# A change to a kernel

A Trainium2 kernel in raw Bass. Each change is traced through the code before it is run; then its result is given, and at the end why.

## The inputs

From the reference program:

~~~python
D_MODEL = 1024
BATCH = 1
SEQ = 1024
DEPTH = 2
N_ATTN_HEADS = 8
HEAD_DIM = 64
ATTN_WIDTH = N_ATTN_HEADS * HEAD_DIM
CONV_CHANNELS = D_MODEL - ATTN_WIDTH
MIX_WIDTH = ATTN_WIDTH + CONV_CHANNELS
IN_PROJ_WIDTH = 3 * ATTN_WIDTH + 2 * CONV_CHANNELS
CONV_WIDTH = 31
DILATED_PATTERNS = ((128, 1), (512, 4), (2048, 16))
MAX_DILATION = 16
BLOCK = 128
ROPE_THETA = 10000.0
D_FF = 2816
FFN_CONV_WIDTH = 3
EPS = 1e-6
NEG_INF = -1e30
POS_OFFSET_MAX = 4096
kernel_name = "hybrid_dilated_attn_conformer_convffn"
_drawn_inputs = setup_inputs
def setup_inputs(seed: int = 0) -> dict:
    key = jax.random.key(seed)
    ks = jax.random.split(key, 18)
    f32 = jnp.float32
    nrm = lambda k, shape, scale: jax.random.normal(k, shape, f32) * scale
    x = jax.random.normal(ks[0], (BATCH, SEQ, D_MODEL), f32)
    offsets = jax.random.randint(ks[1], (BATCH, 1), 0, POS_OFFSET_MAX, dtype=jnp.int32)
    positions = (offsets + jnp.arange(SEQ, dtype=jnp.int32)[None, :]).astype(jnp.int32)
    return {
        "x": x,
        "positions": positions,
        "mix_norm_gain": 1.0 + nrm(ks[2], (DEPTH, D_MODEL), 0.02),
        "w_in": nrm(ks[3], (DEPTH, D_MODEL, IN_PROJ_WIDTH), D_MODEL ** -0.5),
        "q_norm_gain": 1.0 + nrm(ks[4], (DEPTH, HEAD_DIM), 0.02),
        "k_norm_gain": 1.0 + nrm(ks[5], (DEPTH, HEAD_DIM), 0.02),
        "conv_dw_kernel": nrm(ks[6], (DEPTH, CONV_WIDTH, CONV_CHANNELS), CONV_WIDTH ** -0.5),
        "conv_dw_bias": nrm(ks[7], (DEPTH, CONV_CHANNELS), 0.02),
        "conv_ln_gain": 1.0 + nrm(ks[8], (DEPTH, CONV_CHANNELS), 0.02),
        "conv_ln_bias": nrm(ks[9], (DEPTH, CONV_CHANNELS), 0.02),
        "w_out": nrm(ks[10], (DEPTH, MIX_WIDTH, D_MODEL), MIX_WIDTH ** -0.5),
        "ffn_norm_gain": 1.0 + nrm(ks[11], (DEPTH, D_MODEL), 0.02),
        "w_up": nrm(ks[12], (DEPTH, D_MODEL, 2 * D_FF), D_MODEL ** -0.5),
        "ffn_dw_kernel": nrm(ks[13], (DEPTH, FFN_CONV_WIDTH, 2 * D_FF), FFN_CONV_WIDTH ** -0.5),
        "ffn_dw_bias": nrm(ks[14], (DEPTH, 2 * D_FF), 0.02),
        "w_down": nrm(ks[15], (DEPTH, D_FF, D_MODEL), D_FF ** -0.5),
    }
def setup_inputs(seed=0):
    import zlib
    import numpy as np
    out = dict(_drawn_inputs(seed))
    spreads = {}
    factors = {'mix_norm_gain': 3.887,
     'q_norm_gain': 8.0,
     'k_norm_gain': 8.0,
     'conv_ln_gain': 4.141,
     'conv_ln_bias': 4.359,
     'ffn_norm_gain': 2.908,
     'ffn_dw_bias': 2.895}
    for name, (base, spread) in spreads.items():
        noise = np.random.default_rng([zlib.crc32(name.encode()), seed]).standard_normal(out[name].shape)
        drawn = base * np.exp(spread * noise) if base else spread * noise
        out[name] = __import__('jax').numpy.asarray(drawn.astype(out[name].dtype))
    for name, factor in factors.items():
        out[name] = (out[name] * factor).astype(out[name].dtype)
    return out
~~~

## The kernel

This version passes the check below. Parts that the changes do not touch are left out, as marked.

~~~python
from contextlib import ExitStack
import numpy as np
import concourse.bass as bass
import concourse.mybir as mybir
F32 = mybir.dt.float32
F32R = mybir.dt.float32r
I32 = mybir.dt.int32
ALU = mybir.AluOpType
ACT = mybir.ActivationFunctionType
AX = mybir.AxisListType
P = 128
D_MODEL = 1024
SEQ = 1024
DEPTH = 2
HEADS = 8
HEAD_DIM = 64
ATTN = HEADS * HEAD_DIM
CONV_CH = D_MODEL - ATTN
TAPS = 31
PATTERNS = ((128, 1), (512, 4), (2048, 16))
ROPE_THETA = 10000.0
D_FF = 2816
FFN_TAPS = 3
EPS = 1e-6
NEG = -1e30
SCALE = HEAD_DIM ** -0.5
KT = D_MODEL // P
TB = SEQ // P
BANK = 512
CT = CONV_CH // P
PAIRS = HEADS // 2
HALF = HEAD_DIM // 2
HPT = P // HALF
QKG = 2 * HEADS // HPT
FT = D_FF // P
GROUPS = FT // 2
U_CONV, U_QK, U_V = 0, 2, 2 * CT + 2 * QKG
U_OUT = U_V + PAIRS
U_FFN = U_OUT + KT
UNITS = U_FFN + 3 * FT
M_PROJ, M_SCORE = 0, U_OUT
M_OUT = M_SCORE + HEADS * TB
M_UP = M_OUT + 2 * KT
MM = M_UP + 2 * FT
STAT_B = 2 + QKG + 2
SMALL = 2 + QKG + 1
B_QK, B_MEAN, B_LN, B_NORM2 = 1, 1 + QKG, 2 + QKG, 3 + QKG
S_QK, S_LN, S_NORM2 = 1, 1 + QKG, 2 + QKG
SQ_ADDS = KT // 2 - 1
QK_STORES = 16 * 4 * HPT * QKG
TURN_HEADS = 4
TURNS = HEADS // TURN_HEADS
STEPS = TURN_HEADS * TB
DOWN = GROUPS * KT
X_UPD = 2 * KT + DOWN
C_PAR = TAPS + 3
F_PAR = FFN_TAPS + 1
assert CT == QKG
TAPS_OWN, TAPS_NEXT, TAPS_LATE, TAPS_ATTN = range(1, 9), range(9, 18), range(18, 20), range(20, TAPS)
TAPS_AT = (0, 1, 1, 1, 1, 1, 0, 1)
assert TURN_HEADS * sum(TAPS_AT) >= CT // TURNS * len(TAPS_ATTN)
def turn_schedule():
    fills = []
    for n in range(STEPS + 6):
        if 2 <= n < STEPS + 2:
            qb = (n - 2) % TB
            for a in range(0, qb + 1, 4):
                fills.append((n, "p", n - 2, a, min(a + 4, qb + 1)))
        if n >= 21 and (n - 21) % (2 * TB) == 0:
            for half in range(2):
                fills.append((n, "o", (n - 21) // (2 * TB), half, None))
    return fills
FILLS = turn_schedule()
PT_TURN = len(FILLS)
assert PT_TURN % 2 == 0
LAST_FILL = [max(i for i, f in enumerate(FILLS) if f[1] == "p" and f[2] == n) for n in range(STEPS)]
def reduction_parts():
    rest, parts = 2 * np.pi, []
    for bits in (8, 8, 12):
        e = np.floor(np.log2(rest)) + 1 - bits
        part = float(np.floor(rest / 2.0 ** e) * 2.0 ** e)
        parts.append(part)
        rest -= part
    return parts + [float(np.float32(rest))]
def trunk(nc, xT, positions, weights, gains, qk_gains, conv_par, ffn_par, inv_freq, mask, outT):
    ctx = ExitStack()
    with ctx:
        def sb(name, shape, dt=F32, to=ctx):
            return to.enter_context(nc.sbuf_tensor(name, shape, dt))
        def sem(name):
            return ctx.enter_context(nc.semaphore(name))
# ... lines 92 to 94 left out
        w_raw = [sb(f"w_raw{i}", [P, 1024]) for i in range(2)]
        w_hi = [sb(f"w_hi{i}", [P, 1024], F32R) for i in range(2)]
        w_lo = [sb(f"w_lo{i}", [P, 1024], F32R) for i in range(2)]
        cos = sb("cos", [P, SEQ])
        sin = sb("sin", [P, SEQ])
        logcount = sb("logcount", [P, SEQ])
        rinv = sb("rinv", [P, SEQ])
        ident = sb("ident", [P, P])
        ones = sb("ones", [P, P])
        headsum = sb("headsum", [P, HPT])
        neghalf = sb("neghalf", [P, 1])
        gain = sb("gain", [P, DEPTH * 2, KT])
        qkg = sb("qkg", [P, DEPTH * QKG, 2])
        cpar = sb("cpar", [P, DEPTH * CT, C_PAR])
        fpar = sb("fpar", [P, DEPTH * 2 * FT, F_PAR])
        small = sb("small", [P, TB * HPT])
        row_sum = small[:, 0:2 * TB].rearrange("p (h b) -> p h b", h=2)
        row_rec = small[:, 2 * TB:3 * TB]
        neg_max = small[:, 3 * TB:3 * TB + 4]
        freq = small[:, 3 * TB + 4:3 * TB + 5]
        eps_ms = sb("eps_ms", [P, TB])
        mixer = ExitStack()
        y = sb("y", [P, CT, SEQ], to=mixer)
        u_pad = sb("u_pad", [P, CT, TAPS - 1 + SEQ], to=mixer)
        squares1 = [y[:, c, :] for c in range(CT)] + [u_pad[:, c, 0:SEQ] for c in range(CT)]
        proj = ExitStack()
        m2 = sb("m2", [P, SEQ], to=proj); m4 = sb("m4", [P, SEQ], to=proj)
        o1 = sb("o1", [P, SEQ], to=proj); o2 = sb("o2", [P, SEQ], to=proj)
        tg = sb("tg", [P, SEQ], to=proj); ta = sb("ta", [P, SEQ], to=proj)
        sa = sb("sa", [P, SEQ], to=proj); sb_ = sb("sb_", [P, SEQ], to=proj)
        v_raw = (o1, ta, tg, ta)
        proj.close()
        attn = ExitStack()
        q_st = [sb("q_st", [P, SEQ], F32R, to=attn)[:], x_hi[:, PAIRS, :]]
        k_hh = [sb("k_hh", [P, SEQ], F32R, to=attn)[:], x_hi[:, PAIRS + 1, :]]
        k_ll = [sb("k_ll", [P, SEQ], F32R, to=attn)[:], x_hi[:, PAIRS + 2, :]]
        sc = [sb(f"sc{i}", [P, SEQ], to=attn) for i in range(3)]
        pT = [sb(f"pT{i}", [P, TB, P], to=attn) for i in range(2)]
        vp = [x_lo[:, PAIRS + i, :].bitcast(F32).rearrange("p (b c) -> p b c", b=TB) for i in range(2)]
        attn.close()
        mixer.close()
        ug = sb("ug", [P, FFN_TAPS - 1 + SEQ]); uv = sb("uv", [P, FFN_TAPS - 1 + SEQ])
        cg = sb("cg", [P, SEQ]); cv = sb("cv", [P, SEQ])
        sq = [sb(f"sq{i}", [P, SEQ])[:] for i in range(2)]
        squares2 = [cg[:], cv[:], sq[0], sq[1], ug[:, 2:], uv[:, 2:], cv[:], sq[0]]
        assert GROUPS % 2
        h_odd = [sb(f"h_{part}_odd", [P, 2, SEQ], F32R) for part in ("hi", "lo")]
        h_even = [sb(f"h_{part}_even", [P, 2, SEQ], F32R) for part in ("hi", "lo")]
        h_hi, h_lo = zip(h_even, h_odd)
        w_hi.append(sb("w_hi2", [P, 1024], F32R))
        w_lo.append(sb("w_lo2", [P, 1024], F32R))
        mm = [ctx.enter_context(nc.psum_tensor(f"mm{i}", [P, 2 * BANK], F32)) for i in range(2)]
        aux = [ctx.enter_context(nc.psum_tensor(f"aux{i}", [P, 2 * BANK], F32)) for i in range(2)]
        stat_b, stat_s = aux
        o_nat = rinv[:].rearrange("p (b c) -> p b c", b=TB)
        qk_scratch = nc.dram_tensor("qk_scratch", (2 * HEADS, 2, 2, HALF, SEQ), F32, kind="Internal").ap()
        v_scratch = nc.dram_tensor("v_scratch", (PAIRS, P, TB, P), F32, kind="Internal").ap()
        const_loaded = sem("const_loaded")
        positions_loaded = sem("positions_loaded")
        params_loaded = sem("params_loaded")
        x_loaded = [sem(f"x_loaded{t}") for t in range(KT)]
        raw_loaded = [sem(f"raw_loaded{i}") for i in range(2)]
        w_hi_ready = sem("w_hi_ready")
        weights_split = sem("weights_split")
        consts_ready = sem("consts_ready")
        rope_reduced = sem("rope_reduced"); rope_sin = sem("rope_sin"); rope_full = sem("rope_full")
        rope_ready = sem("rope_ready")
        mm_full = sem("mm_full")
        mm_read = sem("mm_read")
        statb_full = sem("statb_full"); statb_read = sem("statb_read")
        small_full = sem("small_full"); small_read = sem("small_read")
        pow_done = sem("pow_done")
        widened = sem("widened")
# ... lines 168 to 194 left out
        N_PARAMS = 4
        quarter = SEQ // HPT
        def at(l, per_layer, base, step=0, i=0):
            return l * per_layer + i * step + base
        def up_unit(g, n):
            return n if g == 0 else 6 * g - 2 + n
        def down_unit(g):
            return 8 + 6 * g if g < GROUPS - 1 else 3 * FT - 2
        def raw_count(l, base, step=0, i=0):
            return (l * (UNITS // 2) + i * (step // 2) + (base // 2 + 1)) * 16
        def plain(eng):
            eng.sem_inc(waits_passed, 1)
        block = ctx.enter_context(nc.Block())
        @block.sync
        def _(sp):
# ... lines 210 to 217 left out
            with sp.Fori(0, DEPTH) as l:
                def load(slot, base, step=0, i=0):
                    sp.wait_ge(weights_split, at(l, UNITS, base + 1, step, i))
                    sp.dma_start(w_raw[slot][:], weights[l, i * step + base]).then_inc(raw_loaded[slot], 16)
                def load_pair(base, step=0, i=0):
                    load(0, base, step, i)
                    load(1, base + 1, step, i)
                def store_qk(g):
                    for part, tiles, done in ((0, (m2, m4), qk_hi), (1, (o1, o2), qk_lo)):
                        for n, o in enumerate(tiles):
                            sp.wait_ge(done, at(l, 2 * QKG, 1 + n, 2, g))
                            for h in range(HPT):
                                sp.dma_start(qk_scratch[g * HPT + h, part, n],
                                             o[h * HALF:(h + 1) * HALF, :]).then_inc(qk_stored, 16)
                def load_head(b, h):
                    def rows(which, *part):
                        src = qk_scratch[(which * HEADS + h,) + part]
                        return src.rearrange("n d s -> (n d) s" if part else "a n d s -> (a n d) s")
                    sp.dma_start(q_st[b].bitcast(F32), rows(0)).then_inc(head_loaded[b], 16)
                    for half in (slice(0, HEAD_DIM), slice(HEAD_DIM, P)):
                        sp.dma_start(k_hh[b][half, :].bitcast(F32), rows(1, 0)).then_inc(head_loaded[b], 16)
                        sp.dma_start(k_ll[b][half, :].bitcast(F32), rows(1, 1)).then_inc(head_loaded[b], 16)
                def load_v(b, pair):
                    sp.dma_start(vp[b], v_scratch[pair]).then_inc(v_loaded[b], 16)
# ... lines 242 to 248 left out
                def store_v(t):
                    sp.wait_ge(v_turned, at(l, PAIRS, t + 1))
                    sp.dma_start(v_scratch[t], (sb_ if t % 2 else sa)[:].rearrange("p (b c) -> p b c", b=TB)
                                 ).then_inc(v_stored[t], 16)
# ... lines 253 to 288 left out
        def _(pe):
            pe.wait_ge(consts_ready, 3)
            pe.wait_ge(rope_sin, 2)
            for acc, src in ((mm[0], o1), (mm[1], o2)):
                for c in range(HPT):
                    last = pe.matmul(acc[:, c * quarter:(c + 1) * quarter], ta[:, c * P:(c + 1) * P],
                                     src[:, 0:quarter], start=True, stop=True)
            last.then_inc(rope_full, 1)
            pe.wait_ge(rope_ready, 2)
            plain(pe)
            def split_product(acc, w, operand, start, stop):
                wh, wl = w
                xh, xl = operand
                last = None
                for n, (a, b) in enumerate(((wh, xh), (wh, xl), (wl, xh))):
                    for half in range(2):
                        cols = slice(half * BANK, (half + 1) * BANK)
                        last = pe.matmul(acc[:, cols], a, b[:, cols], start=start and n == 0, stop=stop and n == 2)
                return last
            with pe.Fori(0, DEPTH) as l:
                def unit(slot, buf, ubase, mbase, ustep=0, mstep=0, i=0, norm=None, midway={}):
                    pe.wait_ge(weights_split, at(l, UNITS, ubase + 3, ustep, i))
                    pe.wait_ge(mm_read, at(l, MM, mbase + 1, mstep, i))
                    for k in range(KT):
                        cols = slice(k * P, (k + 1) * P)
                        if norm is not None:
                            pe.wait_ge(x_split, at(l, 2 * KT, norm * KT + k + 1))
                        if k in midway:
                            midway[k]()
                        last = split_product(mm[buf], (w_hi[slot][:, cols], w_lo[slot][:, cols]),
                                             (x_hi[:, k, :], x_lo[:, k, :]), k == 0, k == KT - 1)
                    last.then_inc(mm_full, 1)
                def sums(sources, rhs, n, s0, step=0, i=0):
                    pe.wait_ge(small_read, at(l, SMALL, s0 + 1, step, i))
                    for b in range(TB):
                        for src in sources:
                            last = pe.matmul(stat_s[:, b * n:(b + 1) * n], src[:, b * P:(b + 1) * P], rhs,
                                             start=src is sources[0], stop=src is sources[-1])
                    last.then_inc(small_full, 1)
                def spread(wide, s0, b0, step=0, i=0):
                    pe.wait_ge(widened, at(l, SMALL, s0 + 1, step, i))
                    pe.wait_ge(statb_read, at(l, STAT_B, b0 + 1, step, i))
                    for b in range(TB):
                        last = pe.matmul(stat_b[:, b * P:(b + 1) * P], wide[:, b * P:(b + 1) * P], ident[:],
                                         start=True, stop=True)
                    last.then_inc(statb_full, 1)
                def norm_sums(squares, norm, s0):
                    pe.wait_ge(sq_added, at(l, 2 * SQ_ADDS, (norm + 1) * SQ_ADDS))
                    pe.wait_ge(sq_added2, at(l, 2, norm + 1))
                    sums((squares[0], squares[KT // 2]), ones[:, 0:1], 1, s0)
# ... lines 339 to 356 left out
                def turn_v(t):
                    pe.wait_ge(v_ready, at(l, PAIRS, t + 1))
                    if t == 0:
                        pe.wait_ge(small_read, at(l, SMALL, S_LN + 1))
                    else:
                        pe.wait_ge(v_turned, at(l, PAIRS, t))
                    src = v_raw[t]
                    for b in range(TB):
                        last = pe.transpose(stat_s[:, b * P:(b + 1) * P], src[:, b * P:(b + 1) * P], ident[:])
                    last.then_inc(v_turn_full, 1)
                turn_v(0)
                unit(0, 0, U_V + 2, U_V + 2)
# ... lines 369 to 375 left out
                with pe.Fori(0, TURNS) as i:
                    def scores(n):
# ... lines 378 to 384 left out
                        for a in range(0, keys, BANK):
                            z = min(a + BANK, keys)
                            for k in (k_hh, k_ll):
                                last = pe.matmul(mm[n % 2][:, a:z], q_st[b][:, qb * P:(qb + 1) * P], k[b][:, a:z],
                                                 start=k is k_hh, stop=k is k_ll)
                        last.then_inc(mm_full, 1)
                    def turn(f):
                        n, kind, which, a, z = FILLS[f]
# ... lines 393 to 402 left out
                        for c, block_ in enumerate(blocks):
                            last = pe.transpose(bank[:, c * P:(c + 1) * P], block_, ident[:])
                        last.then_inc(pt_full, 1)
                    def attend(n):
                        h, qb = n // TB, n % TB
# ... lines 408 to 416 left out
                        for kb in range(qb + 1):
                            last = pe.matmul(out, pT[n % 2][:, kb, :], vp[b][:, kb, hh * HEAD_DIM:(hh + 1) * HEAD_DIM],
                                             start=kb == 0, stop=kb == qb)
                        last.then_inc(step_done, 1)
                    for n in range(STEPS + 6):
                        if n < STEPS:
                            scores(n)
                        for f in range(PT_TURN):
                            if FILLS[f][0] == n and FILLS[f][1] == "p":
                                turn(f)
                        if 3 <= n < STEPS + 3:
                            attend(n - 3)
                        for f in range(PT_TURN):
                            if FILLS[f][0] == n and FILLS[f][1] == "o":
                                turn(f)
                def out_unit(u, k0, midway=None):
                    pe.wait_ge(weights_split, at(l, UNITS, U_OUT + u + 3))
                    for b in range(2):
                        if midway and b:
                            midway()
                        pe.wait_ge(mm_read, at(l, MM, M_OUT + 2 * u + b + 1))
                        for k in range(4):
                            cols = slice((b * 4 + k) * P, (b * 4 + k + 1) * P)
                            last = split_product(mm[b], (w_hi[u % 2][:, cols], w_lo[u % 2][:, cols]),
                                                 (x_hi[:, k0 + k, :], x_lo[:, k0 + k, :]), k == 0, k == 3)
                        last.then_inc(mm_full, 1)
                pe.wait_ge(conv_y, at(l, CT, CT))
                for half in range(2):
                    cols = slice(half * BANK, (half + 1) * BANK)
                    pe.wait_ge(pt_read[half], at(l, TURNS * PT_TURN // 2, TURNS * PT_TURN // 2 + 1))
                    for c in range(CT):
                        last = pe.matmul(stat_b[:, cols], ones[:], y[:, c, cols], start=c == 0, stop=c == CT - 1)
                last.then_inc(statb_full, 1)
                pe.wait_ge(o_split, at(l, 2 * PAIRS, 2 * PAIRS))
                out_unit(0, 0)
                def ln_sums():
                    pe.wait_ge(ln_added, at(l, CT - 1, CT - 1))
                    pe.wait_ge(o_read, at(l, HEADS, HEADS + 2))
                    sums((tg[:],), ones[:, 0:1], 1, S_LN)
                out_unit(1, 0, midway=ln_sums)
                out_unit(2, 0, midway=lambda: spread(sb_, S_LN, B_LN))
                out_unit(3, 0)
                pe.wait_ge(mix_conv, at(l, CT, CT))
                for u in range(4, 8):
                    out_unit(u, 4)
                def up(g, n, j=0, **more):
                    unit(up_unit(g, n) % 3, n % 2, U_FFN + up_unit(g, n), M_UP + 4 * g + n, 12, 8, j, **more)
                def down(g, j=0):
                    f = down_unit(g)
                    pe.wait_ge(weights_split, at(l, UNITS, U_FFN + f + 4, 12, j))
                    pe.wait_ge(hidden_ready, at(l, FT, 2 * g + 3, 4, j))
                    for m in range(KT):
                        pe.wait_ge(down_read, at(l, DOWN, g * KT + m + 1, 2 * KT, j))
                        cols = slice(m * P, (m + 1) * P)
                        for k in range(2):
                            s = (f + k) % 3
                            last = split_product(aux[m % 2], (w_hi[s][:, cols], w_lo[s][:, cols]),
                                                 (h_hi[g % 2][:, k, :], h_lo[g % 2][:, k, :]), k == 0, k == 1)
                        last.then_inc(down_full, 1)
                up(0, 0, norm=1)
                up(0, 1, midway={2: lambda: norm_sums(squares2, 1, S_NORM2),
                                 6: lambda: spread(cv, S_NORM2, B_NORM2)})
                up(0, 2)
                up(0, 3)
                pe.wait_ge(statb_read, at(l, STAT_B, B_NORM2 + 2))
                pe.wait_ge(small_read, at(l, SMALL, S_NORM2 + 2))
                plain(pe)
                with pe.Fori(0, GROUPS // 2) as j:
                    for g in (1, 2):
                        for n in range(4):
                            up(g, n, j)
                        down(g - 1, j)
                down(GROUPS - 1)
        @block.scalar
        def _(act):
            act.sem_inc(statb_read, 1)
            act.sem_inc(small_read, 1)
# ... lines 494 to 500 left out
            act.wait_ge(const_loaded, 16)
            plain(act)
            with act.Fori(0, DEPTH) as l:
                def hi(slot, base, step=0, i=0):
                    raw = base % 2
                    act.wait_ge(raw_loaded[raw], raw_count(l, base, step, i))
                    act.activation(w_hi[slot][:], w_raw[raw][:], ACT.Copy).then_inc(w_hi_ready, 1)
                def unit_done(mbase, mstep=0, i=0):
                    act.wait_ge(mm_full, at(l, MM, mbase + 1, mstep, i))
                def small_mean(width, s0, count, step=0, i=0, eps=EPS):
                    act.wait_ge(small_full, at(l, SMALL, s0 + 1, step, i))
                    if s0 == 0:
                        act.activation(eps_ms[:], stat_s[:, 0:width], ACT.Copy, bias=EPS * EPS, scale=EPS / count)
                    act.activation(small[:, 0:width], stat_s[:, 0:width], ACT.Copy, bias=eps,
                                   scale=1.0 / count).then_inc(small_read, 1)
                def widen(wide, n, s0, step=0, i=0):
                    act.wait_ge(pow_done, at(l, SMALL, s0 + 1, step, i))
                    act.activation(wide[:].rearrange("p (g w) -> p g w", g=TB * n),
                                   small[:, 0:TB * n].unsqueeze(2).broadcast_to([P, TB * n, P // n]),
                                   ACT.Copy).then_inc(widened, 1)
                def split_x(norm, t, updates):
                    act.wait_ge(x_updated, at(l, X_UPD, updates + t + 1))
                    act.activation(x_hi[:, t, :], x[:, t, :], ACT.Copy, scale=gain[:, l * 2 + norm, t:t + 1]
                                   ).then_inc(x_hi_ready, 1)
                def square(norm, t, squares):
                    if t >= KT - 2:
                        act.wait_ge(sq_added, at(l, 2 * SQ_ADDS, norm * SQ_ADDS + t - KT + 3))
                    act.activation(squares[t], x[:, t, :], ACT.Square).then_inc(x_sq, 1)
# ... lines 529 to 534 left out
                def read_rinv(b0):
                    act.wait_ge(statb_full, at(l, STAT_B, b0 + 1))
                    act.activation(rinv[:], stat_b[:], ACT.Copy).then_inc(statb_read, 1)
                def conv_gate(c):
                    act.wait_ge(gate_pre, at(l, CT, 1, 1, c))
                    act.activation(o2[:], o2[:], ACT.Sigmoid).then_inc(gate_sig, 1)
                def conv_first_tap(c):
                    act.wait_ge(conv_u, at(l, CT, 1, 1, c))
                    act.activation(y[:, c, :], u_pad[:, c, 0:SEQ], ACT.Identity, bias=cpar[:, l * CT + c, TAPS:TAPS + 1],
                                   scale=cpar[:, l * CT + c, 0:1]).then_inc(conv_first, 1)
                def qk_read(half, mbase, i=0):
                    unit_done(mbase + half, 4, i)
                    act.activation((ta, tg)[half][:], mm[half][:], ACT.Copy)
                    act.activation((sa, sb_)[half][:], mm[half][:], ACT.Square).then_inc(qk_copied, 1)
                    hi(half, mbase + half + 2, 4, i)
                def qk_norm(i):
                    small_mean(TB * HPT, S_QK, HEAD_DIM, 1, i, eps=0.0)
                    widen(sb_, HPT, S_QK, 1, i)
                def qk_split(i):
                    for n, (m, o) in enumerate(((m2, o1), (m4, o2))):
                        act.wait_ge(qk_roped, at(l, 2 * QKG, 1 + n, 2, i))
                        act.activation(m[:].bitcast(F32R), o[:], ACT.Copy).then_inc(qk_hi, 1)
# ... lines 557 to 579 left out
                def read_turned_v(t):
                    act.wait_ge(v_turn_full, at(l, PAIRS, t + 1))
                    if t >= 2:
                        act.wait_ge(v_stored[t - 2], at(l, 16, 16))
                    act.activation((sb_ if t % 2 else sa)[:], stat_s[:], ACT.Copy).then_inc(v_turned, 1)
                unit_done(U_V)
                hi(0, U_V + 2)
# ... lines 587 to 599 left out
                    def exps(n):
                        h, qb = n // TB, n % TB
                        s = sc[n % 3][:, 0:(qb + 1) * P]
                        act.wait_ge(mm_read, at(l, MM, M_SCORE + n + 3, STEPS, i))
                        if qb == 0:
                            act.wait_ge(o_read, at(l, HEADS, h + 1, TURN_HEADS, i))
                        act.activation(s, s, ACT.Exp, bias=neg_max[:, n % 4:n % 4 + 1], scale=-1.0,
                                       accum_out=row_sum[:, h % 2, qb:qb + 1]).then_inc(exp_done, 1)
                    def read_turn(f):
                        n, kind, which, a, z = FILLS[f]
                        act.wait_ge(pt_full, at(l, TURNS * PT_TURN, f + 1, PT_TURN, i))
                        bank = stat_b[:, f % 2 * BANK:(f % 2 + 1) * BANK]
                        if kind == "p":
                            if which >= 2:
                                act.wait_ge(step_done, at(l, HEADS * TB, which - 1, STEPS, i))
                            act.activation(pT[which % 2][:, a:z, :], bank[:, 0:(z - a) * P].rearrange(
                                "p (k q) -> p k q", q=P), ACT.Copy).then_inc(pt_read[f % 2], 1)
                        else:
                            act.activation(x_hi[:, i * 2 + which, a * BANK:(a + 1) * BANK], bank, ACT.Copy
                                           ).then_inc(o_hi, 1)
# ... lines 620 to 628 left out
                def out_done(u):
                    unit_done(M_OUT + 2 * u + 1)
                    hi(u % 2, U_OUT + u + 2)
# ... lines 632 to 655 left out
                unit_done(M_OUT + 13)
                hi(0, U_FFN)
                unit_done(M_OUT + 15)
                for t in range(4, KT):
                    split_x(1, t, 2 * KT)
                hi(1, U_FFN + 1)
                for t in range(4, KT):
                    square(1, t, squares2)
                hi(2, U_FFN + 2)
                small_mean(TB, S_NORM2, D_MODEL)
                widen(cv, 1, S_NORM2)
                read_rinv(B_NORM2)
                def up(g, n, j=0, ahead=True):
                    f, q, t = up_unit(g, n), 4 * g + n, 2 * g + n // 2
                    unit_done(M_UP + q, 8, j)
                    if ahead:
                        hi(f % 3, U_FFN + f + 3, 12, j)
                    u, c = ((ug, cg), (uv, cv))[n % 2]
                    act.wait_ge(mm_read, at(l, MM, M_UP + q + 3, 8, j))
                    if n % 2:
                        act.wait_ge(hidden_ready, at(l, FT, t + 1, 4, j))
                    par = fpar[:, l * 2 * FT + q + j * 8, :]
                    act.activation(c[:], u[:, 2:2 + SEQ], ACT.Identity, bias=par[:, 3:4], scale=par[:, 2:3]
                                   ).then_inc(tap_first, 1)
                    act.wait_ge(taps_done, at(l, 2 * FT, q + 1, 8, j))
                    if n % 2 == 0:
                        act.activation(cg[:], cg[:], ACT.Silu).then_inc(gate_ready, 1)
                    else:
                        act.wait_ge(hidden_f32, at(l, FT, t + 1, 4, j))
                        act.activation(h_hi[g % 2][:, n // 2, :], cv[:], ACT.Copy).then_inc(hidden_hi, 1)
                for n in range(4):
                    up(0, n, ahead=n < 3)
                with act.Fori(0, GROUPS // 2) as j:
                    for g in (1, 2):
                        f = up_unit(g, 0)
                        hi((f - 1) % 3, U_FFN + f + 2, 12, j)
                        for n in range(4):
                            up(g, n, j)
                        act.wait_ge(down_full, at(l, DOWN, g * KT, 2 * KT, j))
                        hi((f + 4) % 3, U_FFN + f + 7, 12, j)
        @block.vector
        def _(dve):
            dve.sem_inc(weights_split, 2)
            dve.sem_inc(mm_read, 2)
            dve.sem_inc(down_read, 2)
            dve.sem_inc(o_read, 2)
            dve.sem_inc(hidden_ready, 1)
            dve.sem_inc(qk_stored, 16)
            dve.sem_inc(pt_read[1], 1)
            dve.memset(ones[:], 1.0)
            dve.memset(neghalf[:], -0.5)
            dve.memset(headsum[:], 0.0)
            dve.drain()
            for h in range(HPT):
                dve.memset(headsum[h * HALF:(h + 1) * HALF, h:h + 1], 1.0)
            dve.drain().then_inc(consts_ready, 1)
            dve.wait_ge(positions_loaded, 16 * (HPT + 1))
            ang, turns = (t[:, 0:quarter] for t in (sb_, m2))
            dve.tensor_copy(ang, sa[:, 0:quarter].bitcast(I32))
            dve.drain()
            dve.tensor_scalar(ang, ang, freq, None, ALU.mult)
            dve.drain()
            for dst, shift in ((o1[:, 0:quarter], 0.0), (o2[:, 0:quarter], 0.25)):
# ... lines 719 to 724 left out
                src = ang
                for part in reduction_parts():
                    dve.scalar_tensor_tensor(dst, turns, -part, src, ALU.mult, ALU.add)
                    dve.drain()
                    src = dst
# ... lines 730 to 738 left out
            dve.wait_ge(const_loaded, 16)
            plain(dve)
            with dve.Fori(0, DEPTH) as l:
                def lo(slot, base, step=0, i=0):
                    dve.wait_ge(w_hi_ready, at(l, UNITS, base + 1, step, i))
                    dve.tensor_tensor(w_lo[slot][:], w_raw[base % 2][:], w_hi[slot][:].bitcast(F32),
                                      ALU.subtract).then_inc(weights_split, 1)
                def split_x(norm, t):
                    dve.wait_ge(x_hi_ready, at(l, 2 * KT, norm * KT + t + 1))
                    dve.scalar_tensor_tensor(x_lo[:, t, :], x[:, t, :], gain[:, l * 2 + norm, t:t + 1],
                                             x_hi[:, t, :].bitcast(F32), ALU.mult, ALU.subtract).then_inc(x_split, 1)
                def scaled(dst, buf, mbase, mstep=0, i=0):
                    dve.wait_ge(mm_full, at(l, MM, mbase + 1, mstep, i))
                    dve.tensor_tensor(dst, mm[buf][:], rinv[:], ALU.mult).then_inc(mm_read, 1)
                def add_square(t, squares, norm):
                    dve.wait_ge(x_sq, at(l, 2 * KT, norm * KT + t + 1))
                    add = dve.tensor_tensor(squares[KT // 2], squares[KT // 2], squares[t], ALU.add)
                    if t == KT - 1:
                        add.then_inc(sq_added2, 1)
                    dve.drain()
# ... lines 759 to 766 left out
                def taps(c, which):
                    for j in which:
                        dve.scalar_tensor_tensor(y[:, c, :], u_pad[:, c, j:j + SEQ], cpar[:, l * CT + c, j:j + 1],
                                                 y[:, c, :], ALU.mult, ALU.add)
                        dve.drain()
                def conv_value(c, mbase, i=0):
                    scaled(u_pad[:, c, TAPS - 1:], 0, mbase, 4, i)
                    lo(0, mbase + 2, 4, i)
                def conv_gate(c, mbase, i=0):
                    dve.wait_ge(qk_stored, at(l, QK_STORES, 16, QK_STORES // QKG, i))
                    scaled(o2[:], 1, mbase, 4, i)
                    dve.drain().then_inc(gate_pre, 1)
                    lo(1, mbase + 2, 4, i)
                def conv_gated(c):
                    dve.wait_ge(gate_sig, at(l, CT, 1, 1, c))
                    dve.tensor_tensor(u_pad[:, c, TAPS - 1:], u_pad[:, c, TAPS - 1:], o2[:], ALU.mult
                                      ).then_inc(conv_u, 1)
                    dve.drain()
                def qk_read(mbase, i=0, between=None):
                    dve.wait_ge(qk_copied, at(l, 2 * QKG, mbase // 2, 2, i))
                    dve.sem_inc(mm_read, 1)
                    lo(0, mbase + 2, 4, i)
                    between()
                    dve.wait_ge(qk_copied, at(l, 2 * QKG, mbase // 2 + 1, 2, i))
                    dve.sem_inc(mm_read, 1)
                    lo(1, mbase + 3, 4, i)
                def qk_norm(i):
                    dve.wait_ge(statb_full, at(l, STAT_B, 2, 1, i))
                    dve.scalar_tensor_tensor(ta[:], ta[:], qkg[:, l * QKG + i, 0:1], stat_b[:], ALU.mult, ALU.mult)
                    dve.scalar_tensor_tensor(tg[:], tg[:], qkg[:, l * QKG + i, 1:2], stat_b[:], ALU.mult,
                                             ALU.mult).then_inc(statb_read, 1)
                    dve.drain().then_inc(qk_normed, 1)
                def qk_rope(i, read_v=None):
                    dve.wait_ge(qk_stored, at(l, QK_STORES, 16, QK_STORES // QKG, i))
                    dve.tensor_tensor(o1[:], ta[:], cos[:], ALU.mult)
                    dve.tensor_tensor(o2[:], tg[:], cos[:], ALU.mult)
                    dve.drain()
                    dve.wait_ge(qk_sin, at(l, 2 * QKG, 2, 2, i))
                    if read_v:
                        read_v()
                    dve.tensor_tensor(o1[:], o1[:], m2[:], ALU.subtract).then_inc(qk_roped, 1)
                    dve.tensor_tensor(o2[:], o2[:], m4[:], ALU.add).then_inc(qk_roped, 1)
                    dve.drain()
                def qk_split(i):
                    for n, (m, o) in enumerate(((m2, o1), (m4, o2))):
                        dve.wait_ge(qk_hi, at(l, 2 * QKG, 1 + n, 2, i))
                        dve.tensor_tensor(o[:].bitcast(F32R), o[:], m[:], ALU.subtract).then_inc(qk_lo, 1)
# ... lines 814 to 835 left out
                def v_read(t):
                    scaled(v_raw[t][:], t % 2, U_V + t)
                    dve.drain().then_inc(v_ready, 1)
# ... lines 839 to 858 left out
                    def add_mask(n):
                        keys = (n % TB + 1) * P
                        dve.wait_ge(mm_full, at(l, MM, M_SCORE + n + 1, STEPS, i))
                        if n >= 3:
                            dve.wait_ge(pt_full, at(l, TURNS * PT_TURN, LAST_FILL[n - 3] + 1, PT_TURN, i))
                        plain(dve)
                        dve.tensor_tensor_reduce(sc[n % 3][:, 0:keys], mm[n % 2][:, 0:keys],
                                                 logcount[:, SEQ - keys:SEQ], -SCALE, 3e38, ALU.add, ALU.min,
                                                 neg_max[:, n % 4:n % 4 + 1]).then_inc(mm_read, 1)
                    def read_turn(f):
                        n, kind, which, a, z = FILLS[f]
                        if kind == "p":
                            return
                        bank = stat_b[:, f % 2 * BANK:(f % 2 + 1) * BANK]
                        dve.wait_ge(o_hi, at(l, 2 * PAIRS, 2 * which + a + 1, 4, i))
                        out = (slice(None), i * 2 + which, slice(a * BANK, (a + 1) * BANK))
                        dve.tensor_tensor(x_lo[out], bank, x_hi[out].bitcast(F32), ALU.subtract
                                          ).then_inc(pt_read[f % 2], 1)
                        dve.drain().then_inc(o_split, 1)
                    def read_out(h):
                        hh = h % 2
                        dve.wait_ge(step_done, at(l, HEADS * TB, (h + 1) * TB, STEPS, i))
                        dve.reciprocal(row_rec, row_sum[:, hh, :])
                        dve.drain()
                        dve.tensor_tensor(o_nat[:, :, hh * HEAD_DIM:(hh + 1) * HEAD_DIM],
                                          stat_s[:, hh * BANK:(hh + 1) * BANK].rearrange("p (b c) -> p b c", b=TB),
                                          row_rec.unsqueeze(2).broadcast_to([P, TB, HEAD_DIM]),
                                          ALU.mult).then_inc(o_read, 1)
# ... lines 887 to 902 left out
                def add_to_x(m, buf, full, read, fbase, per, fstep=0, i=0, tile=None):
                    dve.wait_ge(full, at(l, per, fbase + 1, fstep, i))
                    t = x[:, m if tile is None else tile, :]
                    dve.tensor_tensor(t, t, buf[:], ALU.add).then_inc(read, 1)
                    dve.drain().then_inc(x_updated, 1)
                def out_add(u):
                    for b in range(2):
                        add_to_x(u % 4 * 2 + b, mm[b], mm_full, mm_read, M_OUT + 2 * u + b, MM)
# ... lines 911 to 927 left out
                for u in range(3, 6):
                    out_add(u)
                    lo(u % 2, U_OUT + 2 + u)
                for t in range(4):
                    split_x(1, t)
                out_add(6)
                lo(0, U_FFN)
                out_add(7)
                for t in range(4, KT):
                    split_x(1, t)
                lo(1, U_FFN + 1)
                for t in range(5, KT):
                    add_square(t, squares2, 1)
                lo(2, U_FFN + 2)
                dve.memset(ug[:, 0:FFN_TAPS - 1], 0.0)
                dve.memset(uv[:, 0:FFN_TAPS - 1], 0.0)
                dve.drain()
                dve.wait_ge(statb_read, at(l, STAT_B, B_NORM2 + 2))
                def up(g, n, j=0, ahead=True, between=()):
                    f, q, t = up_unit(g, n), 4 * g + n, 2 * g + n // 2
                    between = list(between)
                    def other_work():
                        if between:
                            between.pop(0)()
                    u, c = ((ug, cg), (uv, cv))[n % 2]
                    par = fpar[:, l * 2 * FT + q + j * 8, :]
                    scaled(u[:, 2:2 + SEQ], n % 2, M_UP + q, 8, j)
                    if ahead:
                        lo(f % 3, U_FFN + f + 3, 12, j)
                    dve.drain()
                    other_work()
                    dve.wait_ge(tap_first, at(l, 2 * FT, q + 1, 8, j))
                    dve.scalar_tensor_tensor(c[:], u[:, 1:1 + SEQ], par[:, 1:2], c[:], ALU.mult, ALU.add)
                    dve.drain()
                    other_work()
                    dve.scalar_tensor_tensor(c[:], u[:, 0:SEQ], par[:, 0:1], c[:], ALU.mult, ALU.add
                                             ).then_inc(taps_done, 1)
                    dve.drain()
                    if n % 2:
                        other_work()
                        dve.wait_ge(gate_ready, at(l, FT, t + 1, 4, j))
                        dve.tensor_tensor(cv[:], cv[:], cg[:], ALU.mult).then_inc(hidden_f32, 1)
                        dve.drain()
                        other_work()
                        dve.wait_ge(hidden_hi, at(l, FT, t + 1, 4, j))
                        dve.tensor_tensor(h_lo[g % 2][:, n // 2, :], cv[:], h_hi[g % 2][:, n // 2, :].bitcast(F32),
                                          ALU.subtract).then_inc(hidden_ready, 1)
                    assert not between
                def down(g, m, j=0):
                    return lambda: add_to_x(m, aux[m % 2], down_full, down_read, g * KT + m, DOWN, 2 * KT, j)
                for n in range(4):
                    up(0, n, ahead=n < 3)
                with dve.Fori(0, GROUPS // 2) as j:
                    for g in (1, 2):
                        f = up_unit(g, 0)
                        lo((f - 1) % 3, U_FFN + f + 2, 12, j)
                        for n in range(3):
                            up(g, n, j)
                        up(g, 3, j, between=[down(g - 1, m, j) for m in range(4)])
                        for m in range(4, KT):
                            down(g - 1, m, j)()
                        lo((f + 4) % 3, U_FFN + f + 7, 12, j)
                for m in range(KT):
                    down(GROUPS - 1, m)()
        @block.gpsimd
        def _(pool):
            pool.memset(ident[:], 0.0)
            pool.drain()
            pool.affine_select(out=ident[:], in_=ident[:], compare_op=ALU.not_equal, fill=1.0, base=0,
                               pattern=[[-1, P]], channel_multiplier=1)
            pool.drain().then_inc(consts_ready, 1)
            pool.tensor_copy(ta[:, 0:HPT * P].rearrange("p (c h f) -> p c h f", c=HPT, h=HPT),
                             ident[:].rearrange("p (c f) -> p c f", c=HPT).unsqueeze(2).broadcast_to(
                                 [P, HPT, HPT, HALF]))
            pool.drain().then_inc(consts_ready, 1)
            for t in range(KT):
                pool.wait_ge(x_loaded[t], 16)
                pool.sem_inc(x_updated, 1)
            pool.wait_ge(consts_ready, 3)
            pool.wait_ge(rope_ready, 2)
            plain(pool)
            with pool.Fori(0, DEPTH) as l:
                def rsqrt(width, s0, step=0, i=0):
                    pool.wait_ge(small_read, at(l, SMALL, s0 + 2, step, i))
                    pool.tensor_tensor(small[:, 0:width], small[:, 0:width], neghalf[:].broadcast_to([P, width]),
                                       ALU.pow).then_inc(pow_done, 1)
                def add_squares(squares, norm):
                    for t in range(1, KT // 2):
                        pool.wait_ge(x_sq, at(l, 2 * KT, norm * KT + t + 1))
                        pool.tensor_tensor(squares[0], squares[0], squares[t], ALU.add).then_inc(sq_added, 1)
                        pool.drain()
                add_squares(squares1, 0)
                rsqrt(TB, 0)
                with pool.Fori(0, QKG) as i:
                    pool.wait_ge(qk_copied, at(l, 2 * QKG, 2, 2, i))
                    pool.tensor_tensor(sa[:], sa[:], sb_[:], ALU.add).then_inc(qk_sqsum, 1)
                    pool.wait_ge(small_read, at(l, SMALL, S_QK + 2, 1, i))
                    by_head = small[:].rearrange("p (b h) -> p b h", h=HPT)
                    pool.tensor_tensor(by_head, by_head, eps_ms[:].unsqueeze(2).broadcast_to([P, TB, HPT]), ALU.add)
                    pool.drain()
                    rsqrt(TB * HPT, S_QK, 1, i)
                    pool.wait_ge(qk_normed, at(l, QKG, 1, 1, i))
                    pool.wait_ge(qk_stored, at(l, QK_STORES, 16, QK_STORES // QKG, i))
                    pool.tensor_tensor(m2[:], tg[:], sin[:], ALU.mult).then_inc(qk_sin, 1)
                    pool.tensor_tensor(m4[:], ta[:], sin[:], ALU.mult).then_inc(qk_sin, 1)
                for c in range(1, CT):
                    pool.wait_ge(ln_sq, at(l, CT, c + 1))
                    pool.tensor_tensor(tg[:], sa[:] if c == 1 else tg[:], (sa, sb_)[c % 2][:], ALU.add
                                       ).then_inc(ln_added, 1)
                    pool.drain()
                rsqrt(TB, S_LN)
                add_squares(squares2, 1)
                rsqrt(TB, S_NORM2)
def _columns():
    units = []
    for c in range(CT):
        units += [np.arange(P) + 3 * ATTN + c * P, np.arange(P) + 3 * ATTN + CONV_CH + c * P]
        which, grp = divmod(c, HEADS // HPT)
        for half in range(2):
            units.append(np.concatenate([which * ATTN + (grp * HPT + h) * HEAD_DIM + half * HALF + np.arange(HALF)
                                         for h in range(HPT)]))
    for t in range(PAIRS):
        units.append(np.arange(P) + 2 * ATTN + t * P)
    return np.stack(units)
def _tiles(w, cols):
    n = len(cols)
    t = w[:, cols].reshape(KT, P, n, P)
    return t.transpose(2, 1, 0, 3).reshape(n, P, KT * P)
def _per_channel(a, tiles):
    d, n, _ = a.shape
    return np.ascontiguousarray(a.reshape(d, n, tiles, P).transpose(3, 0, 2, 1).reshape(P, d * tiles, n))
def _logcount():
    dist = np.arange(P)[:, None] + SEQ - P - np.arange(SEQ)[None, :]
    count = sum(((dist >= 0) & (dist % d == 0) & (dist <= w)).astype(np.int64) for w, d in PATTERNS)
    return np.where(count > 0, np.log(np.maximum(count, 1)) / SCALE, NEG).astype(np.float32)
def kernel(x, positions, mix_norm_gain, w_in, q_norm_gain, k_norm_gain, conv_dw_kernel, conv_dw_bias, conv_ln_gain,
# ... lines 1064 to 1093 left out
    ins = {
        "xT": a["x"][0].T, "positions": a["positions"].reshape(SEQ), "weights": weights, "gains": gains,
        "qk_gains": qk, "conv_par": conv_par, "ffn_par": ffn_par, "inv_freq": np.tile(freq, HPT)[:, None],
# ... lines 1097 to 1100 left out
    aps = {k: nc.dram_tensor(k, v.shape, mybir.dt.from_np(v.dtype), kind="ExternalInput").ap() for k, v in ins.items()}
    out = nc.dram_tensor("outT", (D_MODEL, SEQ), F32, kind="ExternalOutput").ap()
# ... lines 1103 to 1106 left out
~~~

## The check

Each version is built for the chip and then run in the instruction-level simulator with its race detector on. The run must end, and the outputs must be finite and agree with the reference within bounds. A version can fail by a data race, a semaphore race, a deadlock, NaN or inf, wrong values, a read of memory that it has not written, or a refusal by the build. The simulator fills memory that was never written with NaN and refuses most reads of bytes that still belong to an earlier tile.

## Change 1, to the kernel above

~~~diff
--- before.py
+++ after.py
@@ -116,13 +116,13 @@
         mixer = ExitStack()
         y = sb("y", [P, CT, SEQ], to=mixer)
         u_pad = sb("u_pad", [P, CT, TAPS - 1 + SEQ], to=mixer)
-        squares1 = [y[:, c, :] for c in range(CT)] + [u_pad[:, c, 0:SEQ] for c in range(CT)]
         proj = ExitStack()
         m2 = sb("m2", [P, SEQ], to=proj); m4 = sb("m4", [P, SEQ], to=proj)
         o1 = sb("o1", [P, SEQ], to=proj); o2 = sb("o2", [P, SEQ], to=proj)
         tg = sb("tg", [P, SEQ], to=proj); ta = sb("ta", [P, SEQ], to=proj)
         sa = sb("sa", [P, SEQ], to=proj); sb_ = sb("sb_", [P, SEQ], to=proj)
         v_raw = (o1, ta, tg, ta)
+        squares1 = [y[:, c, :] for c in range(CT)] + [u_pad[:, c, 0:SEQ] for c in (2, 3)] + [m2[:], y[:, 2, :]]
         proj.close()
         attn = ExitStack()
         q_st = [sb("q_st", [P, SEQ], F32R, to=attn)[:], x_hi[:, PAIRS, :]]
@@ -135,7 +135,10 @@
         mixer.close()
         ug = sb("ug", [P, FFN_TAPS - 1 + SEQ]); uv = sb("uv", [P, FFN_TAPS - 1 + SEQ])
         cg = sb("cg", [P, SEQ]); cv = sb("cv", [P, SEQ])
-        sq = [sb(f"sq{i}", [P, SEQ])[:] for i in range(2)]
+        norm2 = ExitStack()
+        sq = [sb(f"sq{i}", [P, SEQ], to=norm2)[:] for i in range(2)]
+        norm2.close()
+        last_w = [sb(f"w_{part}3", [P, 1024], F32R) for part in ("hi", "lo")]
         squares2 = [cg[:], cv[:], sq[0], sq[1], ug[:, 2:], uv[:, 2:], cv[:], sq[0]]
         assert GROUPS % 2
         h_odd = [sb(f"h_{part}_odd", [P, 2, SEQ], F32R) for part in ("hi", "lo")]
@@ -143,6 +146,9 @@
         h_hi, h_lo = zip(h_even, h_odd)
         w_hi.append(sb("w_hi2", [P, 1024], F32R))
         w_lo.append(sb("w_lo2", [P, 1024], F32R))
+        w_hi.append(last_w[0])
+        w_lo.append(last_w[1])
+        LAST_SLOT = 3
         mm = [ctx.enter_context(nc.psum_tensor(f"mm{i}", [P, 2 * BANK], F32)) for i in range(2)]
         aux = [ctx.enter_context(nc.psum_tensor(f"aux{i}", [P, 2 * BANK], F32)) for i in range(2)]
         stat_b, stat_s = aux
@@ -469,7 +475,7 @@
                         pe.wait_ge(down_read, at(l, DOWN, g * KT + m + 1, 2 * KT, j))
                         cols = slice(m * P, (m + 1) * P)
                         for k in range(2):
-                            s = (f + k) % 3
+                            s = LAST_SLOT if f + k == 3 * FT - 1 else (f + k) % 3
                             last = split_product(aux[m % 2], (w_hi[s][:, cols], w_lo[s][:, cols]),
                                                  (h_hi[g % 2][:, k, :], h_lo[g % 2][:, k, :]), k == 0, k == 1)
                         last.then_inc(down_full, 1)
@@ -685,14 +691,22 @@
                         act.activation(h_hi[g % 2][:, n // 2, :], cv[:], ACT.Copy).then_inc(hidden_hi, 1)
                 for n in range(4):
                     up(0, n, ahead=n < 3)
-                with act.Fori(0, GROUPS // 2) as j:
+                def groups(j, last=False):
                     for g in (1, 2):
                         f = up_unit(g, 0)
                         hi((f - 1) % 3, U_FFN + f + 2, 12, j)
                         for n in range(4):
                             up(g, n, j)
+                        if last and g == 2:
+                            hi(LAST_SLOT, U_FFN + f + 7, 12, j)
                         act.wait_ge(down_full, at(l, DOWN, g * KT, 2 * KT, j))
-                        hi((f + 4) % 3, U_FFN + f + 7, 12, j)
+                        if last and g == 2:
+                            plain(act)
+                        else:
+                            hi((f + 4) % 3, U_FFN + f + 7, 12, j)
+                with act.Fori(0, GROUPS // 2 - 1) as j:
+                    groups(j)
+                groups(GROUPS // 2 - 1, last=True)
         @block.vector
         def _(dve):
             dve.sem_inc(weights_split, 2)
@@ -977,16 +991,23 @@
                     return lambda: add_to_x(m, aux[m % 2], down_full, down_read, g * KT + m, DOWN, 2 * KT, j)
                 for n in range(4):
                     up(0, n, ahead=n < 3)
-                with dve.Fori(0, GROUPS // 2) as j:
+                def groups(j, last=False):
                     for g in (1, 2):
                         f = up_unit(g, 0)
+                        own_slot = last and g == 2
                         lo((f - 1) % 3, U_FFN + f + 2, 12, j)
                         for n in range(3):
                             up(g, n, j)
                         up(g, 3, j, between=[down(g - 1, m, j) for m in range(4)])
+                        if own_slot:
+                            lo(LAST_SLOT, U_FFN + f + 7, 12, j)
                         for m in range(4, KT):
                             down(g - 1, m, j)()
-                        lo((f + 4) % 3, U_FFN + f + 7, 12, j)
+                        if not own_slot:
+                            lo((f + 4) % 3, U_FFN + f + 7, 12, j)
+                with dve.Fori(0, GROUPS // 2 - 1) as j:
+                    groups(j)
+                groups(GROUPS // 2 - 1, last=True)
                 for m in range(KT):
                     down(GROUPS - 1, m)()
         @block.gpsimd
~~~

### Trace

1. Hunks in order.
   - Hunk 1 turns `squares1` from y0–y3, u_pad0–u_pad3 into y0–y3, u_pad2, u_pad3, `m2`, y2.
   - Hunk 2 puts `sq0`/`sq1` in an ExitStack that closes at once and places `w_hi3`/`w_lo3` on the same bytes.
   - Hunk 3 appends these as slot 3 of `w_hi`/`w_lo`.
   - Hunk 4 (PE `down`) reads slot 3 for FFN unit 65.
   - Hunk 5 (ACT) peels trip j=4, writes unit 65 to slot 3 before the `down_full` wait, and puts `plain(act)` after it.
   - Hunk 6 (DVE) peels the same trip and moves the unit 65 `lo` ahead of the adds for m=4..7.

2. Addresses from the mixer base, in bytes per partition: y 0–16384, `u_pad` (rows of 4216) 16384–33248, `m2` from 33248 to 37344. FFN view: ug 0–4104, uv to 8208, cg to 12304, cv to 16400, sq0 to 20496, sq1 to 24592. Now w_hi3 is 16400–20496 and w_lo3 20496–24592. Next come h_hi_odd to 32784, h_lo_odd to 40976, then h_even. With 32-byte rounding, ug and uv take 4128 each, moving w_hi3 to 16448 and w_lo3's end to 24640. The top of the allocation does not move, and the closed stack holds the two newest tensors, so the close is in stack order.

3. Do layer 1's squares overwrite slot 3 while PE still runs the last down? ACT squares as soon as x tiles are updated, while PE may be on a later m. y3 ends at 16384, below 16400 or 16448. u_pad2 starts at 16384+8432=24816, above 24592 or 24640. u_pad3 is 29032–33128 and m2 33248–37344. None touches slot 3. The old rows 0 and 1 would have; the new list avoids them.

4. What do u_pad2, u_pad3 and m2 overlay then? They fall in h_hi_odd and h_lo_odd. The last group is g=10, and `h_hi[g % 2]` selects the even pair. The odd pair was last read by down(9). DVE's adds of down(9) waited on `down_full` and come before the down(10) adds whose drain increments `x_updated`. ACT's `split_x` waits on that. The y rows overlay ug, uv, cg, cv, whose last readers are in DVE's up(10,2) and up(10,3), also before those adds. The place of the square calls in ACT's layer start is left out, as it is for the old list.

5. Does reusing y2 as squares[7] destroy squares[2] too early? SQ_ADDS is 3. `square` at t=7 waits `sq_added` at 6l+0+7-8+3 = 6l+2. The pool's second increment completes the add of squares[2]. t=6 waits for 1 and writes m2, which nobody in the pool's sum reads. DVE reads y2 at t=7 after `x_sq` 16l+8. The sum therefore still holds eight distinct squares, and PE reads squares[0]=y0 and squares[4]=u_pad2 after both counters.

6. Is m2 free in layer 0? DVE uses `turns` in m2 during rope reduction. The PE waits `rope_sin` 2 for the sines of o1 and o2; the lines giving their waits on `rope_reduced` are left out, but o1 and o2 are results of the last use of `turns`, with drains between. ACT's sines need those results before its own Fori. After the squares, the pool writes m2 only after `qk_normed`, which DVE gives after its add at t=6. In layer 1 the previous stores of m2 were waited through `qk_stored` long before.

7. Padding of `u_pad`: the memset is in an omitted part, and the printed pool program has none. On DVE it would follow all eight down(10) adds, each behind `down_full`, so slot 3 is no longer being read. Whether it also follows PE's read of u_pad2 rests on the omitted lines; the old sum in row 0 had the same need, and a memset over all rows would serve both. No printed line shows a violation.

8. Unit numbers. FT=22, so 66 FFN units. `down_unit(10)` = 64: k=0 gives slot 64%3=1, k=1 gives 65, which equals `3 * FT - 1`, slot 3. Inside the PE loop f is 8 or 14, so the test never fires. In the writers g=2 gives f=10, and f+7+4·12=65. Other trips: j=0, g=1 writes unit 4+7=11 to slot 8%3=2, and 11%3=2. The middle trip j=2 gives 11+24=35, also slot 2. Reader and writer agree.

9. Order of counts. In the peeled g=2, the hi calls produce 60, then 61–64 from `up`, then 65; DVE's lo calls produce the same sequence. U_FFN=28 and UNITS=94, so unit 65 is 93. `raw_count` gives (47l+22+1+24)·16 = (47l+47)·16, the second raw slot's last load. `lo` waits `w_hi_ready` at 94l+94. PE waits `weights_split` at 94l+28+64+4=94l+96, meaning the initial 2 plus all 94. Correct.

10. Can the earlier placement hang? SP's load of 65 waits `weights_split` at 94l+94, i.e. splits through 63, done in up(10,2). ACT's hi(65) waits only for that load, having passed up(10,3), whose `hidden_f32` DVE gave. DVE's lo(65) then waits ACT, which has not yet waited on `down_full`. PE's down(9) may pause for `down_read` until DVE reaches m=4, but after DVE's up(10,3) nothing more that DVE needs for lo(65) comes from PE. No cycle.

11. Can slot 3's writes meet older readers or other names? sq0 and sq1 are read by pool and DVE in norm 2. `sq_added`, `sq_added2`, then `small_full` bring both to ACT. DVE waits `statb_read` afterwards. cv ends at 16400 or 16448, so `h_lo` reading cv is disjoint. down(9) uses units 62 and 63, slots 2 and 0, so slot 3 needs no `down_full`. Every byte of both tiles is written by `hi` and `lo` before PE's wait of step 9.

12. Does the removal of the last hi drop a protection for slot 0? Unit 63 sits there, and next layer's hi may rewrite it. ACT still waits `down_full` at 88l+16+64=88l+80, all ten earlier downs, followed by `plain(act)`. Its `waits_passed` increment meets no printed wait. Slot 1, unit 64, keeps the same reader as before.

13. DVE neighbours: the h_lo write precedes lo(65) without a drain, but their bytes differ, and the following adds touch x and PSUM. The adds end in drains. The new operands are SBUF F32R like the other slots. The peeled integers j=4 enter the same sums as the default j=0 does. ACT and DVE do 4+1 trips against PE's 5, so per-layer counts are unchanged.

14. Forecast: the riskiest access is layer 1's early square into reused memory beside PE's slot 3 read. It is closed by u_pad2 starting at 24816 above the slot's end and by the `x_updated` wait for the h_odd bytes. The unseen padding and the square order leave a small doubt; the printed lines point to a pass.

Verdict before the run: it passes the check (chance of passing: 86 in 100).

### Result

The version passed the check.

## Why change 1 passed

A near version read memory that it had not written, or went out of bounds:

~~~text
RuntimeError: Attempt to read data for sbuf tensor w_hi3 (id: 53) accessed memory that's potentially conflicting with
  - u_pad (line 89, 
~~~

From that version to this one:

~~~diff
--- before.py
+++ after.py
@@ -117,5 +117,4 @@
         y = sb("y", [P, CT, SEQ], to=mixer)
         u_pad = sb("u_pad", [P, CT, TAPS - 1 + SEQ], to=mixer)
-        squares1 = [y[:, c, :] for c in range(CT)] + [u_pad[:, c, 0:SEQ] for c in range(CT)]
         proj = ExitStack()
         m2 = sb("m2", [P, SEQ], to=proj); m4 = sb("m4", [P, SEQ], to=proj)
@@ -124,4 +123,5 @@
         sa = sb("sa", [P, SEQ], to=proj); sb_ = sb("sb_", [P, SEQ], to=proj)
         v_raw = (o1, ta, tg, ta)
+        squares1 = [y[:, c, :] for c in range(CT)] + [u_pad[:, c, 0:SEQ] for c in (2, 3)] + [m2[:], y[:, 2, :]]
         proj.close()
         attn = ExitStack()
~~~

Slot 3 occupies the former `sq` bytes, 16400–24592 unpadded, and PE reads it for every m of the last `down`. In layer 1, ACT may square tile t once `x_updated` counts the m=t add, while PE is still on later m. Those squares must therefore avoid slot 3.

The new `squares1` does: y3 ends at 16384, `u_pad` row 2 starts at 24816, row 3's square ends at 33128, and m2 starts at 33248. Reusing `y[:, 2, :]` for square 7 is safe because `square` waits for `sq_added` at 6l+2, after Pool has added squares[2]. The bytes above 24592 are the odd hidden pair, last read by down(9).

The near version kept `u_pad` rows 0–3. Row 0's square covers 16384–20480 and row 1's covers 20600–24696, over `w_hi3` and `w_lo3`. Its message names a read of `w_hi3` conflicting with `u_pad`. The likely pair is PE's last `down` and ACT's square 4; the message does not print the instructions.

The deciding rule comes from the code and that message: memory shared under two names may be rewritten only after the older name's last read of what it wrote there. Before the change, unit 65 went to slot 2, `w_hi2`/`w_lo2`, allocated after both odd and even hidden tiles, so the squares did not reach it.

The trace in hindsight. The forecast was right. Step 3 decided it: it compared the new square rows with slot 3 and noted that "The old rows 0 and 1 would have" touched it, which the near version's message confirms for `w_hi3`. Step 5 closed the reuse of y2, and steps 8 and 9 the slot and the counts.

Step 7 rested on left-out lines for the `u_pad` padding, step 4 for where layer 1's squares are called, and step 6 for the rope waits. The pass settles these in the simulator's run only; the chip was not run.

To carry over. When a buffer used late in a loop body is placed over scratch bytes, compare its address range with everything the next trip writes early, and check which wait orders each overlapping write after the last read.
